# A change to a kernel

A Trainium2 kernel in Tile. Each change is traced through the code before it is run; then its result is given, and at the end why.

## The inputs

From the reference program:

~~~python
D_MODEL = 1024
BATCH = 1
SEQ = 1024
DEPTH = 1
A_HEAD_DIM = 64
A_WIDTH = D_MODEL // 2
A_HEADS = A_WIDTH // A_HEAD_DIM
CHUNK = 128
B_HEAD_DIM = 64
B_WIDTH = D_MODEL // 2
B_HEADS = B_WIDTH // B_HEAD_DIM
DILATED_PATTERNS = ((128, 1), (512, 4), (2048, 16))
BAND_BLOCK = 128
MIX_WIDTH = A_WIDTH + B_WIDTH
IN_COLS = 2 * A_WIDTH + 3 * B_WIDTH
N_EXPERTS = 32
TOP_K = 4
D_EXPERT = D_MODEL
SWIGLU_ALPHA = 1.702
SWIGLU_LIMIT = 7.0
MOE_BLOCK = 128
DN_ALPHA = (2 * DEPTH) ** 0.25
DN_BETA = (8 * DEPTH) ** -0.25
LN_EPS = 1e-5
kernel_name = "hybrid_sgu_dilated_attn_moe_deepnorm"
_first_inputs = setup_inputs
_narrow_inputs = setup_inputs
_drawn_inputs = setup_inputs
def setup_inputs(seed: int = 0) -> dict:
    key = jax.random.key(seed)
    ks = jax.random.split(key, 24)
    n = lambda i, shape: jax.random.normal(ks[i], shape, jnp.float32)
    L, D, E, F = DEPTH, D_MODEL, N_EXPERTS, D_EXPERT
    return {
        "x": n(0, (BATCH, SEQ, D)),
        "w_in": n(1, (L, D, IN_COLS)) * D ** -0.5,
        "sgu_w": n(2, (L, A_HEADS, CHUNK, CHUNK)) * CHUNK ** -0.5,
        "sgu_b": 1.0 + 0.02 * n(3, (L, A_HEADS, CHUNK)),
        "sgu_ln_g": 1.0 + 0.02 * n(4, (L, A_WIDTH)),
        "sgu_ln_b": 0.02 * n(5, (L, A_WIDTH)),
        "mix_norm_g": 1.0 + 0.02 * n(6, (L, MIX_WIDTH)),
        "w_out": n(7, (L, MIX_WIDTH, D)) * MIX_WIDTH ** -0.5 * DN_BETA,
        "ln1_g": 1.0 + 0.02 * n(8, (L, D)),
        "ln1_b": 0.02 * n(9, (L, D)),
        "w_router": n(10, (L, D, E)) * D ** -0.5,
        "b_router": 0.01 * n(11, (L, E)),
        "w_gate": n(12, (L, E, D, F)) * D ** -0.5,
        "b_gate": 0.01 * n(13, (L, E, F)),
        "w_up": n(14, (L, E, D, F)) * D ** -0.5,
        "b_up": 0.01 * n(15, (L, E, F)),
        "w_down": n(16, (L, E, F, D)) * F ** -0.5 * DN_BETA,
        "b_down": 0.01 * n(17, (L, E, D)),
        "ln2_g": 1.0 + 0.02 * n(18, (L, D)),
        "ln2_b": 0.02 * n(19, (L, D)),
    }
def setup_inputs(seed=0):
    import zlib
    import numpy as np
    out = dict(_first_inputs(seed))
    spreads = {}
    factors = {'sgu_b': 16.334,
     'sgu_ln_g': 24.293,
     'sgu_ln_b': 19.028,
     'mix_norm_g': 2.782,
     'b_router': 3.549,
     'b_gate': 22.644,
     'b_up': 33.251,
     'b_down': 8.0,
     'ln2_g': 8.482,
     'ln2_b': 8.272}
    for name, (base, spread) in spreads.items():
        noise = np.random.default_rng([zlib.crc32(name.encode()), seed]).standard_normal(out[name].shape)
        drawn = base * np.exp(spread * noise) if base else spread * noise
        out[name] = __import__('jax').numpy.asarray(drawn.astype(out[name].dtype))
    for name, factor in factors.items():
        out[name] = (out[name] * factor).astype(out[name].dtype)
    return out
def setup_inputs(seed=0):
    out = dict(_narrow_inputs(seed))
    wider = {'sgu_b': 3.96, 'sgu_ln_g': 3.68, 'sgu_ln_b': 4.17, 'ln2_g': 3.28, 'ln2_b': 3.28}
    for name, times in wider.items():
        mean = out[name].mean()
        out[name] = (mean + times * (out[name] - mean)).astype(out[name].dtype)
    return out
def setup_inputs(seed=0):
    import zlib
    import numpy as np
    out = dict(_drawn_inputs(seed))
    spreads = {}
    factors = {}
    for name, (base, spread) in spreads.items():
        noise = np.random.default_rng([zlib.crc32(name.encode()), seed]).standard_normal(out[name].shape)
        drawn = base * np.exp(spread * noise) if base else spread * noise
        out[name] = __import__('jax').numpy.asarray(drawn.astype(out[name].dtype))
    for name, factor in factors.items():
        out[name] = (out[name] * factor).astype(out[name].dtype)
    return out
~~~

## The kernel

This version passes the check below. Parts that the changes do not touch are left out, as marked.

~~~python
import math
from contextlib import ExitStack
import numpy as np
import concourse.bass as bass
import concourse.tile as tile
from concourse import mybir
from concourse.bass import ds
FT = mybir.dt.float32
FR = mybir.dt.float32r
BF = mybir.dt.bfloat16
I32 = mybir.dt.int32
U32 = mybir.dt.uint32
AF = mybir.ActivationFunctionType
OP = mybir.AluOpType
AX = mybir.AxisListType
PSUM = bass.MemoryType.PSUM
DRAM = bass.MemoryType.DRAM
T = 1024
D = 1024
P = 128
KT = D // P
NT = T // P
HEADS = 8
E = 32
TOPK = 4
SLOTS = 1152
DUMMY = 128
ALPHA = 2.0 ** 0.25
EPS = 1e-5
SWIGLU_ALPHA = 1.702
LIMIT = 7.0
GELU_C = math.sqrt(2.0 / math.pi)
# ... lines 33 to 40 stand in the diff
    j = np.arange(T)[None, :]
    d = (7 - j // P) * P + p - j % P
    mult = ((d <= 128).astype(np.float64) + ((d % 4 == 0) & (d <= 512)) + (d % 16 == 0)) * (d >= 0)
    tab = np.where(mult > 0, -np.log(np.maximum(mult, 1.0)), BIG)
    f = np.arange(P)[None, :]
    e64 = np.arange(64)[:, None]
    e32 = np.arange(E)[None, :]
    return {
        "c_tab": tab.astype(np.float32),
        "c_ident": (p == f).astype(np.float32),
        "c_le": (p <= f).astype(np.float32),
        "c_lt": (p < f).astype(np.float32),
        "c_dup": (e64 % E == e32).astype(np.float32),
        "c_ecol": np.arange(E, dtype=np.float32)[:, None],
        "c_caps": np.array(CAPS, np.float32)[:, None],
    }
def layer(tc, i, out, dbg=None):
    nc = tc.nc
    V, S, G, TE, SP = nc.vector, nc.scalar, nc.gpsimd, nc.tensor, nc.sync
    top = ExitStack()
    cp = top.enter_context(tc.tile_pool(name="consts", bufs=1))
    dp = top.enter_context(tc.tile_pool(name="scratch", bufs=1, space=DRAM))
    ab = dp.tile([8, P, T], FT, name="ab")
    hs = dp.tile([T + DUMMY, D], FT, name="hs")
    ys = dp.tile([T + DUMMY, D], FT, name="ys")
    table = dp.tile([E * SLOTS, 2], I32, name="table")
    def const(name, shape, src, dt=FT):
        t = cp.tile(shape, dt, name=name)
        G.dma_start(out=t, in_=src)
        return t
    ident = const("ident", [P, P], i["c_ident"])
# ... lines 72 to 74 left out
    perm = cp.tile([64, E], FT, name="perm")
    order = cp.tile([1, E], I32, name="order")
    ovf = cp.tile([1, 2 * MAXOV + 1], I32, name="ovf")
    def rsqrt(pool, v, n, tag):
        y = pool.tile([P, n], FT, name=tag + "_y", bufs=2)
        w = pool.tile([P, n], FT, name=tag + "_w", bufs=2)
        V.tensor_scalar(y.bitcast(I32), v.bitcast(I32), 1, None, op0=OP.arith_shift_right)
        V.tensor_scalar(y.bitcast(I32), y.bitcast(I32), -1, MAGIC, op0=OP.mult, op1=OP.add)
        for _ in range(3):
            V.tensor_tensor(w, y, y, op=OP.mult)
            V.scalar_tensor_tensor(w, w, -0.5, v, op0=OP.mult, op1=OP.mult)
            V.scalar_tensor_tensor(y, w, 1.5, y, op0=OP.add, op1=OP.mult)
        return y
    def split(hi, lo, src):
        S.activation(hi, src, AF.Copy)
        V.tensor_tensor(lo, src, hi.bitcast(FT), op=OP.subtract)
    def mm3(o, ah, al, bh, bl, start, stop):
        TE.matmul(o, ah, bh, start=start, stop=False)
        TE.matmul(o, ah, bl, start=False, stop=False)
        TE.matmul(o, al, bh, start=False, stop=stop)
# ... lines 95 to 97 left out
    with tc.tile_pool(name="a", bufs=1) as A, tc.tile_pool(name="ap", bufs=1, space=PSUM) as AP:
        xh, xl = [], []
        raw_of = {}
        def load_seg(g, s):
            off = {"q": 0, "k": 1024, "va": 2048, "vg": 3072, "u": 4096}[s]
            r = A.tile([P, KT, P], FT, name="raw", bufs=3)
            SP.dma_start(out=r, in_=i["w_in"][g][:, off:off + 1024])
            return r
        def load_w(g, s):
            r = load_seg(g, s)
            h = A.tile([P, KT, P], FR, name="wh", bufs=2)
            l = A.tile([P, KT, P], FR, name="wl", bufs=2)
            split(h, l, r)
            return h, l
        def load_v(g):
            h = A.tile([P, KT, 2, P], FR, name="vh")
            l = A.tile([P, KT, 2, P], FR, name="vl")
            for n, s in enumerate(("va", "vg")):
                r = load_seg(g, s)
                split(h[:, :, n, :], l[:, :, n, :], r)
            return h, l
        def load_x(k):
            r = A.tile([P, T], FT, name="raw", bufs=3)
# ... lines 121 to 130 left out
        G.dma_start(out=tab, in_=i["c_tab"])
        ws = A.tile([P, HEADS, P], FT, name="ws")
        G.dma_start(out=ws, in_=i["sgu_wT"])
        le = A.tile([P, P], FT, name="le")
        G.dma_start(out=le, in_=i["c_le"])
        V.tensor_tensor(ws, ws, le.unsqueeze(1).to_broadcast([P, HEADS, P]), op=OP.mult)
        lng = A.tile([P, 512], FT, name="lng")
        G.dma_start(out=lng, in_=i["sgu_ln_g"].to_broadcast([P, 512]))
        lnb = A.tile([P, 512], FT, name="lnb")
        G.dma_start(out=lnb, in_=i["sgu_ln_b"].to_broadcast([P, 512]))
# ... lines 141 to 193 left out
        def sgu(g, w):
            vn = vn_of.pop(g)
            at = A.tile([P, T], FT, name="t4", bufs=3)
            for half in range(2):
                u = A.tile([P, 512], FT, name="u2", bufs=2)
                gelu2(u, proj_T(w, half), [P, 512])
                ps = AP.tile([P, 4, P], FT, name="mm", bufs=2)
                for n in range(4):
                    for h in range(2):
                        TE.matmul(ps[h * 64:h * 64 + 64, n], vn[:, half * 4 + n, h * 64:h * 64 + 64],
                                  ws[:, g * 2 + h, :], start=True, stop=True)
                t = A.tile([P, 512], FT, name="t2", bufs=3)
                V.tensor_tensor(t.rearrange("p (n c) -> p n c", c=P), ps,
                                bs[:, g:g + 1, :].to_broadcast([P, 4, P]), op=OP.add)
                V.scalar_tensor_tensor(at[:, half * 512:half * 512 + 512], u, 0.5, t, op0=OP.mult, op1=OP.mult)
            add_sq(0, g, at)
        q_of, k_of = {}, {}
        def queries(g, w):
            qh = [A.tile([P, T], FR, name=f"qh{h}") for h in range(2)]
            ql = A.tile([P, T], FR, name="ql")
            for half in range(2):
                ps = proj_T(w, half)
                s = slice(half * 512, half * 512 + 512)
                for h in range(2):
                    c = slice(h * 64, h * 64 + 64)
                    for o in range(2):
                        S.activation(qh[h][o * 64:o * 64 + 64, s], ps[c], AF.Copy, scale=-0.125)
                    V.scalar_tensor_tensor(ql[c, s], ps[c], -0.125, qh[h][c, s].bitcast(FT),
                                           op0=OP.mult, op1=OP.subtract)
            q_of[g] = qh, ql
        def keys(g, w):
            ks = [A.tile([P, T], FR, name=f"ks{h}") for h in range(2)]
            for half in range(2):
                ps = proj_T(w, half)
                s = slice(half * 512, half * 512 + 512)
                for h in range(2):
                    c = slice(h * 64, h * 64 + 64)
                    o = slice(64 - h * 64, 128 - h * 64)
                    S.activation(ks[h][c, s], ps[c], AF.Copy)
                    V.tensor_tensor(ks[h][o, s], ps[c], ks[h][c, s].bitcast(FT), op=OP.subtract)
            k_of[g] = ks
        def attend(g):
            (qh, ql), ks, va = q_of[g], k_of[g], va_of[g]
            bt = A.tile([P, T], FT, name="t4", bufs=3)
            for qt in range(NT):
                n = (qt + 1) * P
                pts = []
                for h in range(2):
                    c = slice(h * 64, h * 64 + 64)
                    t = slice(qt * P, qt * P + P)
                    ps = AP.tile([P, T], FT, name="s", bufs=2)
                    for b in range(0, n, 512):
                        e = min(max(n, b + 256), b + 512)
                        TE.matmul(ps[:, b:e], qh[h][:, t], ks[h][:, b:e], start=True, stop=False)
                        TE.matmul(ps[:, b:e], ql[c, t], ks[h][c, b:e], start=False, stop=True)
                    pr = A.tile([P, T], FT, name="pr", bufs=2)
                    m = A.tile([P, 3], FT, name="m", bufs=4)
                    V.tensor_tensor_reduce(pr[:, :n], ps[:, :n], tab[:, T - n:], scale=1.0, scalar=3.0e38,
                                           op0=OP.add, op1=OP.min, accum_out=m[:, 0:1])
                    S.activation(pr[:, :n], pr[:, :n], AF.Exp, bias=m[:, 0:1], scale=-1.0, accum_out=m[:, 1:2])
                    V.reciprocal(m[:, 2:3], m[:, 1:2])
                    V.tensor_scalar(pr[:, :n], pr[:, :n], m[:, 2:3], None, op0=OP.mult)
                    pt = A.tile([P, T], FT, name="pt", bufs=3)
                    for b in range(0, n, 512):
                        e = min(n, b + 512)
                        tp = AP.tile([P, 512], FT, name="tp", bufs=1)
                        for o in range(b, e, P):
                            TE.transpose(tp[:, o - b:o - b + P], pr[:, o:o + P], ident)
                        S.activation(pt[:, b:e], tp[:, :e - b], AF.Copy)
                    pts.append(pt)
                po = AP.tile([P, P], FT, name="po", bufs=1)
                for kt in range(qt + 1):
                    for h in range(2):
                        TE.matmul(po[h * 64:h * 64 + 64], va[:, kt, h * 64:h * 64 + 64],
# ... lines 268 to 270 left out
        values(0, wv0)
        queries(0, load_w(0, "q"))
        keys(0, load_w(0, "k"))
        for g in range(1, 4):
            sgu(g - 1, load_w(g - 1, "u"))
            values(g, load_v(g))
            attend(g - 1)
            queries(g, load_w(g, "q"))
            keys(g, load_w(g, "k"))
        sgu(3, load_w(3, "u"))
        attend(3)
    with tc.tile_pool(name="b", bufs=1) as B, tc.tile_pool(name="bp", bufs=1, space=PSUM) as BP:
        zero = B.tile([P, D], FT, name="zero")
        V.memset(zero, 0.0)
        for scr in (hs, ys):
            for n in range(DUMMY // P):
                SP.dma_start(out=scr[T + n * P:T + (n + 1) * P], in_=zero)
        fill = B.tile([96, E * SLOTS // 96, 2], I32, name="fill")
        G.memset(fill, 0)
        G.iota(fill[:, :, 0:1].rearrange("p s c -> p (s c)"), pattern=[[0, E * SLOTS // 96 // DUMMY], [1, DUMMY]],
               base=T, channel_multiplier=0)
        SP.dma_start(out=table.rearrange("(p s) c -> p (s c)", p=96), in_=fill.rearrange("p s c -> p (s c)"))
        tok = B.tile([P, NT], I32, name="tok")
        G.iota(tok, pattern=[[P, NT]], base=0, channel_multiplier=1)
        ie_i = B.tile([P, E], I32, name="iei")
        G.iota(ie_i, pattern=[[1, E]], base=0, channel_multiplier=0)
        ie = B.tile([P, E], FT, name="ie")
        V.tensor_copy(ie, ie_i)
        lt = B.tile([P, P], FT, name="lt")
        G.dma_start(out=lt, in_=i["c_lt"])
        ltb = B.tile([P, P], BF, name="ltb")
        V.tensor_copy(ltb, lt)
        oneb = B.tile([P, P], BF, name="oneb")
        V.memset(oneb, 1.0)
        ones = B.tile([P, 2], FT, name="ones")
        V.memset(ones, 1.0)
        mg = B.tile([P, 8], FT, name="mg")
        G.dma_start(out=mg, in_=i["mix_g"])
        rows = {}
        for n, w in (("ln1_g", D), ("ln1_b", D), ("b_router", E)):
            rows[n] = B.tile([P, w], FT, name="r" + n)
# ... lines 312 to 317 stand in the diff
            SP.dma_start(out=r, in_=ab[k])
            w = B.tile([P, D], FT, name="wor", bufs=2)
            SP.dma_start(out=w, in_=i["w_out"][:, k, :])
            h = B.tile([P, T], FR, name=f"mh{k}")
            l = B.tile([P, T], FR, name=f"ml{k}")
            S.activation(h, r, AF.Copy, scale=mg[:, k:k + 1])
            V.scalar_tensor_tensor(l, r, mg[:, k:k + 1], h.bitcast(FT), op0=OP.mult, op1=OP.subtract)
            mh.append(h)
            ml.append(l)
            h = B.tile([P, D], FR, name=f"oh{k}")
            l = B.tile([P, D], FR, name=f"ol{k}")
            split(h, l, w)
            oh.append(h)
            ol.append(l)
        pss = BP.tile([P, 16, 2], FT, name="b", bufs=8)
        for x in range(2):
            for t in range(NT):
                TE.matmul(pss[:, x * NT + t, :], sq[x][:, t * P:t * P + P], ones, start=True, stop=True)
        ms = B.tile([P, 16], FT, name="ms")
        V.tensor_scalar(ms, pss[:, :, 0], 1.0 / 512, EPS, op0=OP.mult, op1=OP.add)
        rr = rsqrt(B, ms, 16, "rr")
        def mix(t):
            ps = [BP.tile([P, 512], FT, name="b", bufs=8) for _ in range(4)]
            c = slice(t * P, t * P + P)
            for x in range(2):
                for k in range(4):
                    for half in range(2):
                        d = slice(half * 512, half * 512 + 512)
                        mm3(ps[x * 2 + half], mh[x * 4 + k][:, c], ml[x * 4 + k][:, c],
                            oh[x * 4 + k][:, d], ol[x * 4 + k][:, d], k == 0, k == 3)
            return ps
        sels = []
        def norm_route(t, ps):
            xr = B.tile([P, D], FT, name="xr", bufs=2)
            SP.dma_start(out=xr, in_=i["x"][t * P:t * P + P])
            h = B.tile([P, D], FT, name="h", bufs=2)
            S.activation(xr, xr, AF.Copy, scale=ALPHA)
            st = B.tile([P, 2, 6], FT, name="st", bufs=2)
            for half in range(2):
                d = slice(half * 512, half * 512 + 512)
                V.scalar_tensor_tensor(xr[:, d], ps[half], rr[:, t:t + 1], xr[:, d], op0=OP.mult, op1=OP.add)
                V.scalar_tensor_tensor(xr[:, d], ps[2 + half], rr[:, NT + t:NT + t + 1], xr[:, d],
                                       op0=OP.mult, op1=OP.add)
                V.bn_stats(st[:, half], xr[:, d])
            mv = B.tile([P, 2], FT, name="mv", bufs=2)
            V.bn_aggr(mv, st)
            V.tensor_scalar(mv[:, 1:2], mv[:, 1:2], EPS, None, op0=OP.add)
            rs = rsqrt(B, mv[:, 1:2], 1, "rl")
            V.tensor_scalar(xr, xr, mv[:, 0:1], rs, op0=OP.subtract, op1=OP.mult)
# ... lines 367 to 375 stand in the diff
                for n in range(4):
                    k = q * 4 + n
                    TE.transpose(tp[:, n], h[:, k * P:k * P + P], ident)
                S.activation(hT[:, q * 4:q * 4 + 4], tp, AF.Copy)
            pl = BP.tile([P, P], FT, name="b", bufs=8)
            for k in range(KT):
                TE.matmul(pl[:E], wr[:, k, :], hT[:, k, :], start=k == 0, stop=k == KT - 1)
            lT = B.tile([E, P], FT, name="lT", bufs=2)
            V.tensor_copy(lT, pl[:E])
            pt = BP.tile([P, E], FT, name="b", bufs=8)
            TE.transpose(pt, lT, ident[:E, :E])
            lg = B.tile([P, E], FT, name="lg", bufs=2)
            V.tensor_tensor(lg, pt, rows["b_router"], op=OP.add)
            m8 = B.tile([P, 8], FT, name="m8", bufs=2)
            V.max(m8, lg)
            x8 = B.tile([P, 8], U32, name="x8", bufs=2)
            V.max_index(x8, m8, lg)
# ... lines 393 to 395 left out
            V.tensor_scalar(g4[:, 4:8], m8[:, :TOPK], m8[:, 0:1], None, op0=OP.subtract)
            den = B.tile([P, 2], FT, name="den", bufs=2)
            S.activation(g4[:, :4], g4[:, 4:8], AF.Exp, accum_out=den[:, 0:1])
            V.reciprocal(den[:, 1:2], den[:, 0:1])
            pay = B.tile([P, TOPK, 2], I32, name="pay", bufs=2)
            V.tensor_scalar(pay.bitcast(FT)[:, :, 1], g4[:, :4], den[:, 1:2], None, op0=OP.mult)
            V.tensor_copy(pay[:, :, 0], tok[:, t:t + 1].to_broadcast([P, TOPK]))
            sel = B.tile([P, 2, E], BF, name="sel", bufs=2)
            V.tensor_scalar(sel[:, 0], ie, xf[:, 0:1], None, op0=OP.is_equal)
            for j in range(1, TOPK):
                V.scalar_tensor_tensor(sel[:, 0], ie, xf[:, j:j + 1], sel[:, 0], op0=OP.is_equal, op1=OP.add)
            pp = BP.tile([P, E], FT, name="b", bufs=8)
            TE.matmul(pp, ltb, sel[:, 0], start=True, stop=t == 0)
            if t:
                TE.matmul(pp, oneb, sels[-1][:, 1], start=False, stop=True)
                V.tensor_tensor(sel[:, 1], sel[:, 0], sels[-1][:, 1], op=OP.add)
            else:
                V.tensor_copy(sel[:, 1], sel[:, 0])
            sels.append(sel)
            pos = B.tile([P, TOPK], FT, name="pos", bufs=2)
            junk = B.tile([P, E], FT, name="junk", bufs=2)
            for j in range(TOPK):
                V.scalar_tensor_tensor(junk, ie, xf[:, j:j + 1], pp, op0=OP.is_equal, op1=OP.mult,
                                       accum_out=pos[:, j:j + 1])
            dst = B.tile([P, TOPK], I32, name="dst", bufs=2)
            V.scalar_tensor_tensor(dst, xf, float(SLOTS), pos, op0=OP.mult, op1=OP.add)
            for j in range(TOPK):
                w = G.indirect_dma_start(
                    out=table, out_offset=bass.IndirectOffsetOnAxis(ap=dst[:, j:j + 1], axis=0),
                    in_=pay[:, j, :], in_offset=None)
# ... lines 426 to 431 stand in the diff
            nxt = mix(t + 1) if t + 1 < NT else None
            norm_route(t, prev)
            prev = nxt
        pc = BP.tile([P, E], FT, name="b", bufs=8)
        TE.matmul(pc, oneb, sels[-1][:, 1], start=True, stop=True)
        V.tensor_copy(cnt, pc[:64])
        key = B.tile([64, E], FT, name="key")
        V.scalar_tensor_tensor(key, pc[:64], float(E), ie[:64], op0=OP.mult, op1=OP.subtract)
        kc = B.tile([64, 4], FT, name="kc")
        jk = B.tile([64, E], FT, name="jk")
        V.scalar_tensor_tensor(jk, key, 1.0, dup, op0=OP.mult, op1=OP.mult, accum_out=kc[:, 0:1])
        V.tensor_scalar(jk, key, kc[:, 0:1], None, op0=OP.is_gt, op1=OP.add, accum_out=kc[:, 1:2])
        V.tensor_scalar(perm, ie[:64], kc[:, 1:2], None, op0=OP.is_equal)
        po = BP.tile([P, E], FT, name="b", bufs=8)
        TE.matmul(po[:1], ecol, perm[:E], start=True, stop=True)
# ... lines 447 to 450 left out
        V.scalar_tensor_tensor(jk[:E], cnt[:E], 1.0, dup[:E], op0=OP.mult, op1=OP.mult, accum_out=vc[:, 1:2])
        pr = BP.tile([E, 2], FT, name="b", bufs=8)
        TE.matmul(pr, perm[:E], vc[:, 0:2], start=True, stop=True)
        caps = B.tile([E, 1], FT, name="caps")
        G.dma_start(out=caps, in_=i["c_caps"])
        V.tensor_tensor(vc[:, 2:3], pr[:, 1:2], caps, op=OP.subtract)
        ij_i = B.tile([E, MAXOV], I32, name="iji")
        G.iota(ij_i, pattern=[[1, MAXOV]], base=0, channel_multiplier=0)
        ij = B.tile([E, MAXOV], FT, name="ij")
        V.tensor_copy(ij, ij_i)
        V.tensor_scalar(jk[:E, :8], ij[:, :8], 128.0, None, op0=OP.mult)
        V.tensor_scalar(jk[:E, 8:16], jk[:E, :8], vc[:, 2:3], None, op0=OP.is_lt, op1=OP.add, accum_out=vc[:, 3:4])
        pe = BP.tile([E, 2], FT, name="b", bufs=8)
        TE.matmul(pe, lt[:E, :E], vc[:, 3:5], start=True, stop=True)
        V.tensor_copy(vc[:, 5:6], pe[:, 0:1])
        V.tensor_tensor(vc[:, 6:7], vc[:, 5:6], vc[:, 3:4], op=OP.add)
        own = B.tile([E, MAXOV], FT, name="own")
        V.tensor_scalar(own, ij, vc[:, 5:6], None, op0=OP.is_ge)
        V.scalar_tensor_tensor(own, ij, vc[:, 6:7], own, op0=OP.is_lt, op1=OP.mult)
        vb = B.tile([E, 2], FT, name="vb")
        V.tensor_copy(vb[:, 0:1], pr[:, 0:1])
        V.scalar_tensor_tensor(vb[:, 1:2], vc[:, 5:6], -128.0, caps, op0=OP.mult, op1=OP.add)
        V.scalar_tensor_tensor(vb[:, 1:2], vb[:, 0:1], float(SLOTS), vb[:, 1:2], op0=OP.mult, op1=OP.add)
        px = BP.tile([1, 2, MAXOV], FT, name="b", bufs=8)
        for n in range(2):
            TE.matmul(px[:, n], vb[:, n:n + 1], own, start=True, stop=True)
        V.tensor_copy(ovf[:, 0:MAXOV], px[:, 0])
        V.scalar_tensor_tensor(ovf[:, MAXOV:2 * MAXOV], ij[:1], 128.0, px[:, 1], op0=OP.mult, op1=OP.add)
        pn = BP.tile([1, 2], FT, name="b", bufs=8)
        TE.matmul(pn, vc[:, 3:4], ones[:E], start=True, stop=True)
        V.tensor_copy(ovf[:, 2 * MAXOV:2 * MAXOV + 1], pn[:, 0:1])
        if dbg is not None and "table" in dbg:
            SP.dma_start(out=dbg["table"], in_=table)
            SP.dma_start(out=dbg["hs"], in_=hs)
            SP.dma_start(out=dbg["order"], in_=order)
            SP.dma_start(out=dbg["ovf"], in_=ovf)
    early.close()
    if dbg is not None and "table" in dbg:
        top.close()
# ... lines 490 to 509 stand in the diff
        V.memset(left, 0.0)
# ... lines 511 to 566 stand in the diff
            h = C.tile([P, 4, 512], FR, name="wh", bufs=3)
# ... lines 568 to 652 stand in the diff
    with tc.For_i(0, more, 1) as j:
        with tc.tile_pool(name="o", bufs=1) as O, tc.tile_pool(name="op", bufs=1, space=PSUM) as OPS:
            e = SP.value_load(ovf[0:1, ds(j, 1)], min_val=0, max_val=E - 1)
            row = SP.value_load(ovf[0:1, ds(j + MAXOV, 1)], min_val=0, max_val=E * SLOTS - P)
            tg = O.tile([P, 2], I32, name="tg")
            SP.dma_start(out=tg, in_=table[ds(row, P)])
# ... lines 659 to 667 stand in the diff
                for q in range(2):
                    tp = OPS.tile([P, 4, P], FT, name="b", bufs=8)
                    for n in range(4):
                        k = q * 4 + n
                        TE.transpose(tp[:, n], src[:, k * P:k * P + P], ident)
                    split(h[:, q * 4:q * 4 + 4], l[:, q * 4:q * 4 + 4], tp)
                return h, l
            def times(a, c0, cols):
                ps = OPS.tile([P, 512], FT, name="b", bufs=8)
                for kq in range(2):
                    raw = O.tile([P, 4, 512], FT, name="raw", bufs=3)
                    SP.dma_start(out=raw, in_=i["w_moe"][ds(e, 1), cols[kq]].rearrange("a p c -> p (a c)"))
                    h = O.tile([P, 4, 512], FR, name="wh", bufs=2)
                    l = O.tile([P, 4, 512], FR, name="wl", bufs=2)
                    split(h, l, raw)
                    for n in range(4):
                        k = kq * 4 + n
                        mm3(ps, a[0][:, k], a[1][:, k], h[:, n], l[:, n], k == 0, k == KT - 1)
                return ps
            xs = turned(x, "x")
            act = O.tile([P, D], FT, name="act")
            for half in range(2):
                d = slice(half * 512, half * 512 + 512)
                v = []
                for m in range(2):
                    ps = times(xs, e, [half * 4 + m, half * 4 + 2 + m])
                    t = O.tile([P, 512], FT, name="gu", bufs=2)
                    V.tensor_tensor(t, ps, bias[:, m, d], op=OP.add)
                    v.append(t)
                gu_chain(O, v[0], v[1], P, "t", act[:, d])
            as_ = turned(act, "a")
            o = O.tile([P, D], FT, name="out")
# ... lines 700 to 707 stand in the diff
        gb = []
        for n in ("ln2_g", "ln2_b"):
            t = Z.tile([P, D], FT, name="r" + n)
            G.dma_start(out=t, in_=i[n].to_broadcast([P, D]))
            gb.append(t)
        for t in range(NT):
            y = Z.tile([P, D], FT, name="y", bufs=8)
            SP.dma_start(out=y, in_=ys[t * P:t * P + P])
            st = Z.tile([P, 2, 6], FT, name="st", bufs=4)
# ... lines 717 to 720 left out
            V.tensor_scalar(mv[:, 1:2], mv[:, 1:2], EPS, None, op0=OP.add)
            rs = rsqrt(Z, mv[:, 1:2], 1, "r")
            V.tensor_scalar(y, y, mv[:, 0:1], rs, op0=OP.subtract, op1=OP.mult)
            V.tensor_tensor(y, y, gb[0], op=OP.mult)
            V.tensor_tensor(y, y, gb[1], op=OP.add)
            S.dma_start(out=out[t * P:t * P + P], in_=y)
    top.close()
def laid_out(i):
    x = i["x"][0]
    w = i["w_in"][0].reshape(KT, P, 5, 4, P)
    w = w[:, :, [2, 3, 4, 1, 0]].transpose(3, 1, 2, 0, 4)
    def chunks(m):
        m = m[0].reshape(E, 2, 4, P, 2, 512).transpose(4, 1, 0, 3, 2, 5)
        return m.reshape(2, 2, E, P, 2048)
    g, u, d = chunks(i["w_gate"]), chunks(i["w_up"]), chunks(i["w_down"])
    order = [m[h, q] for h in range(2) for q in range(2) for m in (g, u)]
    order += [d[h, q] for h in range(2) for q in range(2)]
    a = {
        "x": x,
        "xT": x.T.reshape(KT, P, T).transpose(1, 0, 2),
        "w_in": w.reshape(4, P, 5 * KT * P),
        "sgu_wT": i["sgu_w"][0].transpose(2, 0, 1),
        "sgu_b": i["sgu_b"][0].reshape(4, 2, P).transpose(1, 0, 2),
        "mix_g": i["mix_norm_g"][0].reshape(8, P).T,
# ... lines 745 to 751 stand in the diff
    a.update(constants())
    return {n: np.ascontiguousarray(v) for n, v in a.items()}
def kernel(**inputs):
    import concourse.bacc as bacc
    from concourse.bass_utils import run_bass_kernel_spmd
    nc = bacc.Bacc("TRN2", target_bir_lowering=False, num_devices=1)
    arrays, aps = {}, {}
    for n, a in laid_out({n: np.asarray(v) for n, v in inputs.items()}).items():
        arrays[f"in_{n}"] = a
        aps[n] = nc.dram_tensor(f"in_{n}", a.shape, mybir.dt.from_np(a.dtype), kind="ExternalInput").ap()
    out = nc.dram_tensor("out_0", (T, D), FT, kind="ExternalOutput").ap()
# ... lines 763 to 765 left out
    return r.results[0]["out_0"].reshape(1, T, D)
~~~

## The check

Each version is built for the chip and then run in the instruction-level simulator with its race detector on. The run must end, and the outputs must be finite and agree with the reference within bounds. A version can fail by a data race, a semaphore race, a deadlock, NaN or inf, wrong values, a read of memory that it has not written, or a refusal by the build. The simulator fills memory that was never written with NaN and refuses most reads of bytes that still belong to an earlier tile. Tile gives a tile its slot at its first write; tiles of one tag take their slots in the order in which the code first writes them, while other ready work may be reordered; a deadlock over slots is found when the kernel is built.

## Change 1, to the kernel above

~~~diff
--- before.py
+++ after.py
@@ -33,8 +33,8 @@
 GELU_K = 0.044715
 BIG = 1.0e30
 MAGIC = 0x5F3759DF
-CAPS = [256] * 5 + [192] * 11 + [128] * 15 + [64]
-ORDER = [r for pair in zip(range(16), range(31, 15, -1)) for r in pair]
+CAPS = [256, 240, 216, 208, 192, 184, 176, 168, 160, 152, 152, 144, 144, 140, 136] + [128] * 16 + [64]
+ORDER = [r for pair in zip(range(15), range(31, 16, -1)) for r in pair] + [16, 15]
 MAXOV = 64
 def constants():
     p = np.arange(P)[:, None]
@@ -312,6 +312,12 @@
             G.dma_start(out=rows[n], in_=i[n].to_broadcast([P, w]))
         wr = B.tile([P, KT, E], FT, name="wr")
         G.dma_start(out=wr, in_=i["w_router"])
+        br = B.tile([3 * E, D], FT, name="y", bufs=2)
+        for q in range(3):
+            G.dma_start(out=br[q * E:q * E + E], in_=i["b_down"])
+        bd = B.tile([3 * E, D], FR, name="bd")
+        S.activation(bd, br, AF.Copy)
+        V.tensor_tensor(bd[E:2 * E], br[E:2 * E], bd[E:2 * E].bitcast(FT), op=OP.subtract)
         mh, ml, oh, ol = [], [], [], []
         for k in range(8):
             r = B.tile([P, T], FT, name="ar", bufs=2)
@@ -367,9 +373,6 @@
             V.tensor_tensor(xr, xr, rows["ln1_g"], op=OP.mult)
             V.tensor_tensor(h, xr, rows["ln1_b"], op=OP.add)
             SP.dma_start(out=hs[t * P:t * P + P], in_=h)
-            y = B.tile([P, D], FT, name="y", bufs=2)
-            S.activation(y, h, AF.Copy, scale=ALPHA)
-            SP.dma_start(out=ys[t * P:t * P + P], in_=y)
             hT = B.tile([P, KT, P], FT, name="hT", bufs=2)
             for q in range(2):
                 tp = BP.tile([P, 4, P], FT, name="b", bufs=8)
@@ -426,6 +429,22 @@
                 for o in writes:
                     tc.declare_no_dep(w.ins, o.ins, reason="every slot is given once")
                 writes.append(w)
+            V.tensor_scalar(lg, lg, m8[:, 0:1], None, op0=OP.subtract)
+            S.activation(lg, lg, AF.Exp)
+            V.scalar_tensor_tensor(lg, lg, den[:, 1:2], sel[:, 0], op0=OP.mult, op1=OP.mult)
+            pg = BP.tile([E, P], FT, name="b", bufs=8)
+            TE.transpose(pg, lg, ident)
+            g3 = B.tile([3 * E, P], FR, name="g3", bufs=2)
+            S.activation(g3[0:E], pg, AF.Copy)
+            S.activation(g3[E:2 * E], pg, AF.Copy)
+            V.tensor_tensor(g3[2 * E:3 * E], pg, g3[0:E].bitcast(FT), op=OP.subtract)
+            y = B.tile([P, D], FT, name="y", bufs=2)
+            for half in range(2):
+                d = slice(half * 512, half * 512 + 512)
+                pb = BP.tile([P, 512], FT, name="b", bufs=8)
+                TE.matmul(pb, g3, bd[:, d], start=True, stop=True)
+                V.scalar_tensor_tensor(y[:, d], h[:, d], ALPHA, pb, op0=OP.mult, op1=OP.add)
+            SP.dma_start(out=ys[t * P:t * P + P], in_=y)
         writes = []
         prev = mix(0)
         for t in range(NT):
@@ -490,20 +509,20 @@
         return
     tv = table.rearrange("(e b p) c -> e b p c", e=E, p=P)
     def gu_chain(pool, gp, up, n, tag, dst, inside=False):
-        g = gp if inside else pool.tile([P, 512], FT, name=tag, bufs=4)
-        u = up if inside else pool.tile([P, 512], FT, name=tag, bufs=4)
-        s = pool.tile([P, 512], FT, name=tag, bufs=4)
+        g = gp if inside else pool.tile([P, 512], FT, name=tag, bufs=3)
+        u = up if inside else pool.tile([P, 512], FT, name=tag, bufs=3)
+        s = pool.tile([P, 512], FT, name=tag, bufs=3)
         V.tensor_scalar(g[:n], gp, LIMIT, None, op0=OP.min)
         S.activation(s[:n], g[:n], AF.Sigmoid, scale=SWIGLU_ALPHA)
         V.tensor_scalar(u[:n], up, -LIMIT, LIMIT, op0=OP.max, op1=OP.min)
         V.scalar_tensor_tensor(u[:n], u[:n], 1.0, g[:n], op0=OP.add, op1=OP.mult)
         V.tensor_tensor(dst[:n], u[:n], s[:n], op=OP.mult)
     with tc.tile_pool(name="c", bufs=1) as C, tc.tile_pool(name="cpsum", bufs=1, space=PSUM) as CP:
-        bhl = C.tile([64, 3, D], FR, name="bhl")
-        for n in range(3):
+        bhl = C.tile([64, 2, D], FR, name="bhl")
+        for n in range(2):
             br = C.tile([64, D], FT, name="raw", bufs=6)
             for q in range(2):
-                G.dma_start(out=br[q * E:q * E + E], in_=i["b_moe"][:, n * D:n * D + D])
+                G.dma_start(out=br[q * E:q * E + E], in_=i["b_gu"][:, n * D:n * D + D])
             S.activation(bhl[:, n], br, AF.Copy)
             V.tensor_tensor(bhl[E:64, n], br[E:64], bhl[E:64, n].bitcast(FT), op=OP.subtract)
         left = C.tile([64, P], FT, name="left")
@@ -511,56 +530,50 @@
         V.memset(left[:, 0:64], 1.0)
         onesr = C.tile([64, P], FT, name="onesr")
         V.memset(onesr, 1.0)
-        blocks = {}
-        class Block:
+        a1 = C.tile([P, KT, 256], FR, name="a1")
+        V.memset(a1.bitcast(FT), 0.0)
+        def bank(shape=(P, 512)):
+            return CP.tile(list(shape), FT, name="b", bufs=8)
+        class Job:
             pass
         def fetch(r):
-            cap = CAPS[r]
+            b = Job()
+            b.r, b.n = r, CAPS[r]
+            b.wide = b.n > P
             e = G.value_load(order[0:1, r:r + 1], min_val=0, max_val=E - 1)
-            nb = -(-cap // P)
+            nb = -(-b.n // P)
             tg = C.tile([P, nb, 2], I32, name="tg", bufs=4)
             G.dma_start(out=tg, in_=tv[ds(e, 1), 0:nb].rearrange("a b p c -> p (a b) c"))
-            res = []
-            for b in range(nb):
-                k = Block()
-                k.n = min(P, cap - b * P)
-                k.full = k.n == P
-                k.idx = tg[:k.n, b, 0:1]
-                k.gate = tg.bitcast(FT)[:k.n, b, 1:2]
-                k.x = C.tile([P, D], FT, name="xg", bufs=3)
+            if b.wide:
+                b.bias = C.tile([P, 16], FT, name="bias", bufs=2)
+                G.dma_start(out=b.bias, in_=i["b_guT"][ds(e, 1)].rearrange("a p c -> p (a c)"))
+            b.parts = []
+            for q in range(nb):
+                k = Job()
+                k.q, k.n = q, min(P, b.n - q * P)
+                k.idx = tg[:k.n, q, 0:1]
+                k.gate = tg.bitcast(FT)[:k.n, q, 1:2]
+                k.x = C.tile([P, D], FT, name="xg", bufs=2)
                 G.indirect_dma_start(out=k.x[:k.n], out_offset=None, in_=hs,
                                      in_offset=bass.IndirectOffsetOnAxis(ap=k.idx, axis=0))
-                res.append(k)
-            blocks[r] = res
-        def stationaries(k, src, tag, q):
-            n = k.n
-            tp = CP.tile([P, 4, n], FT, name="b", bufs=8)
+                b.parts.append(k)
+            return b
+        def turned(hi, lo, src, n):
+            tp = bank((P, 4, n))
             for j in range(4):
                 TE.transpose(tp[:, j], src(j), ident[:n, :n])
-            if k.full:
-                hi, lo = k.hl[tag][0][:, 4 * q:4 * q + 4], k.hl[tag][1][:, 4 * q:4 * q + 4]
-            else:
-                m = k.hl[tag][0]
-                hi, lo = m[:, 4 * q:4 * q + 4, 0:64], m[:, 4 * q:4 * q + 4, 64:128]
-            S.activation(hi, tp, AF.Copy)
-            V.tensor_tensor(lo, tp, hi.bitcast(FT), op=OP.subtract)
-        def room(k, tag, bufs):
-            if not hasattr(k, "hl"):
-                k.hl = {}
-            if k.full:
-                k.hl[tag] = [C.tile([P, KT, P], FR, name=tag + s, bufs=bufs) for s in "hl"]
-            else:
-                k.hl[tag] = [C.tile([P, KT, P], FR, name=tag + "p", bufs=2 if tag == "x" else 1)]
-        def prepare(r):
-            for k in blocks[r]:
-                room(k, "x", 3)
+            split(hi, lo, tp)
+        def prepare(b):
+            n = b.n
+            b.X = C.tile([P, KT, 2 * n], FR, name="xw" if b.wide else "xt", bufs=1 if b.wide else 2)
+            for k in b.parts:
                 for q in range(2):
-                    stationaries(k, lambda j: k.x[:k.n, (4 * q + j) * P:(4 * q + j + 1) * P], "x", q)
-                if k.full and k is not blocks[r][0]:
-                    k.oh = blocks[r][0].oh
-                    continue
-                k.oh = C.tile([64, P], FR, name="oh" if k.full else "ohp", bufs=3)
-                V.tensor_scalar(k.oh, onesr if k.full else left, perm[:, r:r + 1], None, op0=OP.mult)
+                    c = slice(4 * q, 4 * q + 4)
+                    turned(b.X[:, c, k.q * P:k.q * P + k.n], b.X[:, c, n + k.q * P:n + k.q * P + k.n],
+                           lambda j: k.x[:k.n, (4 * q + j) * P:(4 * q + j + 1) * P], k.n)
+            if not b.wide:
+                b.oh = C.tile([64, P], FR, name="oh", bufs=2)
+                V.tensor_scalar(b.oh, onesr if n == P else left, perm[:, b.r:b.r + 1], None, op0=OP.mult)
         def weights(e, c):
             raw = C.tile([P, 4, 512], FT, name="raw", bufs=6)
             SP.dma_start(out=raw, in_=i["w_moe"][ds(e, 1), c].rearrange("a p c -> p (a c)"))
@@ -568,85 +581,114 @@
             l = C.tile([P, 4, 512], FR, name="wl", bufs=3)
             split(h, l, raw)
             return h, l
-        def block_mm(ps, k, tag, w, kq, last):
-            m = k.hl[tag]
-            for j in range(4):
-                kk = kq * 4 + j
-                end = last and j == 3
-                if k.full:
-                    mm3(ps, m[0][:, kk], m[1][:, kk], w[0][:, j], w[1][:, j], False, end)
-                else:
-                    TE.matmul(ps, m[0][:, kk], w[0][:, j], start=False, stop=False)
-                    TE.matmul(ps, m[0][:, kk], w[1][:, j], start=False, stop=end)
-        def begin(k, n, half):
-            ps = CP.tile([P, 512], FT, name="b", bufs=8)
-            TE.matmul(ps, k.oh, bhl[:, n, half * 512:half * 512 + 512], start=True, stop=False)
-            return ps
-        def gate_up(r, e, half):
-            ps = {}
-            for kq in range(2):
-                for m in range(2):
-                    w = weights(e, half * 4 + kq * 2 + m)
-                    for bi, k in enumerate(blocks[r]):
-                        if kq == 0:
-                            ps[bi, m] = begin(k, m, half)
-                        block_mm(ps[bi, m], k, "x", w, kq, kq == 1)
-            for bi, k in enumerate(blocks[r]):
-                k.act = getattr(k, "act", {})
-                a = k.act[half] = C.tile([P, 512], FT, name="act", bufs=4)
-                g, u = ps[bi, 0], ps[bi, 1]
-                if not k.full:
-                    g2 = C.tile([P, 512], FT, name="t", bufs=4)
-                    u2 = C.tile([P, 512], FT, name="t", bufs=4)
-                    for o, p2 in ((g2, g), (u2, u)):
-                        S.activation(o[:64], p2[64:128], AF.Copy)
-                        V.tensor_tensor(o[:64], o[:64], p2[:64], op=OP.add)
-                    g, u = g2, u2
-                gu_chain(C, g[:k.n], u[:k.n], k.n, "t", a, not k.full)
-        def turn(r, half):
-            for k in blocks[r]:
-                if half == 0:
-                    room(k, "a", 2)
-                stationaries(k, lambda j: k.act[half][:k.n, j * P:j * P + P], "a", half)
-        def down(r, e):
-            for k in blocks[r]:
+        def folded(ps, n, lo):
+            t = C.tile([P, 512], FT, name="t", bufs=3)
+            S.activation(t[:n], ps[lo:lo + n], AF.Copy)
+            V.tensor_tensor(t[:n], t[:n], ps[:n], op=OP.add)
+            return t
+        def gate_up(b, e, half):
+            n, ps, v = b.n, [], []
+            for m in range(2):
+                p = bank()
+                TE.matmul(p, b.oh, bhl[:, m, half * 512:half * 512 + 512], start=True, stop=False)
+                for kq in range(2):
+                    h, l = weights(e, half * 4 + kq * 2 + m)
+                    for j in range(4):
+                        x, end = b.X[:, kq * 4 + j], kq == 1 and j == 3
+                        if n == P:
+                            mm3(p, x[:, :P], x[:, P:], h[:, j], l[:, j], False, end)
+                        else:
+                            TE.matmul(p, x, h[:, j], start=False, stop=False)
+                            TE.matmul(p, x, l[:, j], start=False, stop=end)
+                v.append(p if n == P else folded(p, n, 64))
+            b.act[half] = C.tile([P, 512], FT, name="act", bufs=3)
+            gu_chain(C, v[0][:n], v[1][:n], n, "t", b.act[half], n < P)
+        def gate_up_wide(b, e, half):
+            n, v = b.n, []
+            for m in range(2):
+                p = [bank() for _ in range(4)]
+                for kq in range(2):
+                    h, l = weights(e, half * 4 + kq * 2 + m)
+                    for f in range(4):
+                        c = slice(f * P, f * P + P)
+                        for j in range(4):
+                            k = kq * 4 + j
+                            TE.matmul(p[f][:, :2 * n], h[:, j, c], b.X[:, k], start=k == 0, stop=False)
+                            TE.matmul(p[f][:, :256], l[:, j, c], b.X[:, k, :256], start=False, stop=k == KT - 1)
+                t = C.tile([P, 1024], FT, name="tw", bufs=3)
+                for f in range(4):
+                    x2 = C.tile([P, 256], FT, name="sb", bufs=3)
+                    S.activation(x2[:, :n], p[f][:, n:2 * n], AF.Copy)
+                    c = m * 8 + half * 4 + f
+                    V.scalar_tensor_tensor(t[:, f * n:f * n + n], p[f][:, :n], b.bias[:, c:c + 1], x2[:, :n],
+                                           op0=OP.add, op1=OP.add)
+                t = t[:, :4 * n]
+                if m == 0:
+                    V.tensor_scalar(t, t, LIMIT, None, op0=OP.min)
+                    s = C.tile([P, 1024], FT, name="tw", bufs=3)[:, :4 * n]
+                    S.activation(s, t, AF.Sigmoid, scale=SWIGLU_ALPHA)
+                v.append(t)
+            g, u = v
+            V.tensor_scalar(u, u, -LIMIT, LIMIT, op0=OP.max, op1=OP.min)
+            V.scalar_tensor_tensor(u, u, 1.0, g, op0=OP.add, op1=OP.mult)
+            V.tensor_tensor(u, u, s, op=OP.mult)
+            u = u.rearrange("p (f n) -> p f n", f=4)
+            c = slice(half * 4, half * 4 + 4)
+            for k in b.parts:
+                o, w = k.q * P, k.n
+                split(k.A[:, c, 0:w], k.A[:, c, k.lo:k.lo + w], u[:, :, o:o + w])
+        def room(b):
+            b.act = {}
+            for k in b.parts:
+                k.lo = 64 if k.n <= 64 else P
+                k.A = a1 if k.q else C.tile([P, KT, 256], FR, name="a0", bufs=2)
+        def turn(b, half):
+            if not b.wide:
+                k = b.parts[0]
+                c = slice(half * 4, half * 4 + 4)
+                turned(k.A[:, c, 0:k.n], k.A[:, c, k.lo:k.lo + k.n],
+                       lambda j: b.act[half][:k.n, j * P:j * P + P], k.n)
+        def down(b, e):
+            for k in b.parts:
                 k.o = C.tile([P, D], FT, name="o", bufs=2)
             for half in range(2):
                 d = slice(half * 512, half * 512 + 512)
-                ps = {}
+                ps = [bank() for _ in b.parts]
                 for kq in range(2):
-                    w = weights(e, 8 + half * 2 + kq)
-                    for bi, k in enumerate(blocks[r]):
-                        if kq == 0:
-                            ps[bi] = begin(k, 2, half)
-                        block_mm(ps[bi], k, "a", w, kq, kq == 1)
-                for bi, k in enumerate(blocks[r]):
-                    if k.full:
-                        S.activation(k.o[:, d], ps[bi], AF.Copy, scale=k.gate)
-                    else:
-                        t = C.tile([P, 512], FT, name="t", bufs=4)
-                        S.activation(t[:64], ps[bi][64:128], AF.Copy)
-                        V.tensor_tensor(t[:64], t[:64], ps[bi][:64], op=OP.add)
-                        S.activation(k.o[:64, d], t[:64], AF.Copy, scale=k.gate)
-            for k in blocks.pop(r):
+                    h, l = weights(e, 8 + half * 2 + kq)
+                    for k, p in zip(b.parts, ps):
+                        for j in range(4):
+                            kk = kq * 4 + j
+                            a, first, end = k.A[:, kk], kk == 0, kk == KT - 1
+                            if k.lo == P:
+                                mm3(p[:k.n], a[:, :k.n], a[:, P:P + k.n], h[:, j], l[:, j], first, end)
+                            else:
+                                TE.matmul(p[:64 + k.n], a[:, :64 + k.n], h[:, j], start=first, stop=False)
+                                TE.matmul(p[:64 + k.n], a[:, :64 + k.n], l[:, j], start=False, stop=end)
+                for k, p in zip(b.parts, ps):
+                    S.activation(k.o[:k.n, d], p[:k.n] if k.lo == P else folded(p, k.n, 64)[:k.n], AF.Copy,
+                                 scale=k.gate)
+            for k in b.parts:
                 G.indirect_dma_start(out=ys, out_offset=bass.IndirectOffsetOnAxis(ap=k.idx, axis=0),
                                      in_=k.o[:k.n], in_offset=None, compute_op=OP.add)
-        fetch(ORDER[0])
-        prepare(ORDER[0])
+        b = fetch(ORDER[0])
+        prepare(b)
         last = None
         for n, r in enumerate(ORDER):
             e = SP.value_load(order[0:1, r:r + 1], min_val=0, max_val=E - 1)
-            if n + 1 < E:
-                fetch(ORDER[n + 1])
-            gate_up(r, e, 0)
+            nxt = fetch(ORDER[n + 1]) if n + 1 < E else None
+            room(b)
+            gu = gate_up_wide if b.wide else gate_up
+            gu(b, e, 0)
             if last is not None:
                 turn(last[0], 1)
                 down(*last)
-            if n + 1 < E:
-                prepare(ORDER[n + 1])
-            gate_up(r, e, 1)
-            turn(r, 0)
-            last = r, e
+            if nxt is not None:
+                prepare(nxt)
+            gu(b, e, 1)
+            turn(b, 0)
+            last = b, e
+            b = nxt
         turn(last[0], 1)
         down(*last)
     more = nc.values_load(ovf[0:1, 2 * MAXOV:2 * MAXOV + 1], min_val=0, max_val=MAXOV)
@@ -659,9 +701,9 @@
             x = O.tile([P, D], FT, name="x")
             G.indirect_dma_start(out=x, out_offset=None, in_=hs,
                                  in_offset=bass.IndirectOffsetOnAxis(ap=tg[:, 0:1], axis=0))
-            bias = O.tile([P, 3, D], FT, name="bias")
+            bias = O.tile([P, 2, D], FT, name="bias")
             SP.dma_start(out=bias.rearrange("p a c -> p (a c)"),
-                         in_=i["b_moe"][ds(e, 1)].to_broadcast([P, 3 * D]))
+                         in_=i["b_gu"][ds(e, 1)].to_broadcast([P, 2 * D]))
             def turned(src, tag):
                 h = O.tile([P, KT, P], FR, name=tag + "h")
                 l = O.tile([P, KT, P], FR, name=tag + "l")
@@ -700,8 +742,7 @@
             for half in range(2):
                 d = slice(half * 512, half * 512 + 512)
                 ps = times(as_, e, [8 + half * 2, 9 + half * 2])
-                V.tensor_tensor(o[:, d], ps, bias[:, 2, d], op=OP.add)
-                S.activation(o[:, d], o[:, d], AF.Copy, scale=tg.bitcast(FT)[:, 1:2])
+                S.activation(o[:, d], ps, AF.Copy, scale=tg.bitcast(FT)[:, 1:2])
             G.indirect_dma_start(out=ys, out_offset=bass.IndirectOffsetOnAxis(ap=tg[:, 0:1], axis=0),
                                  in_=o, in_offset=None, compute_op=OP.add)
     with tc.tile_pool(name="z", bufs=1) as Z:
@@ -745,7 +786,9 @@
         "w_out": i["w_out"][0].reshape(8, P, D).transpose(1, 0, 2),
         "w_router": i["w_router"][0].reshape(KT, P, E).transpose(1, 0, 2),
         "w_moe": np.stack(order, 1),
-        "b_moe": np.concatenate([i["b_gate"][0], i["b_up"][0], i["b_down"][0]], 1),
+        "b_gu": np.concatenate([i["b_gate"][0], i["b_up"][0]], 1),
+        "b_guT": np.concatenate([i["b_gate"][0], i["b_up"][0]], 1).reshape(E, 16, P).transpose(0, 2, 1),
+        "b_down": i["b_down"][0],
     }
     for n in ("sgu_ln_g", "sgu_ln_b", "ln1_g", "ln1_b", "ln2_g", "ln2_b", "b_router"):
         a[n] = i[n]
~~~

### Trace

1. Hunks, in the diff's order.
- CAPS and ORDER: new capacities, 15 pairs plus `[16, 15]`.
- Pool B setup: `br` on tag "y", and a new tile `bd` [96, 1024] FR.
- `norm_route`: the early `y` block goes. At the end `lg` is overwritten, and `pg`, `g3` (bufs=2), `y` and two `pb` banks are added.
- `gu_chain`: bufs 4 to 3.
- Pool C: `bhl` gets two planes; `a1`, `bias`, `xw`, `xt`, `tw`, `sb` and `a0` are new; wide experts run with tokens as the moving operand.
- Overflow loop: a two-plane `bias` and no down bias.
- `laid_out`: `b_gu`, `b_guT`, `b_down`.

2. CAPS and ORDER. The first list has 15 entries, then 16 of 128 and one 64: 32 in all. `zip(range(15), range(31, 16, -1))` gives 0,31,1,30,...,14,17; with 16,15 every rank occurs once. Overflow rows: cap 240 with 1024 tokens leaves 784, so 7 blocks, ending at 240+896 = 1136, within SLOTS = 1152. Any 128 consecutive filled slots name distinct dummy rows, since the fill pattern has period 128. This closes.

3. Down bias in the router. Rows of `bd` are hi, residual, hi; rows of `g3` are gate hi, gate hi, gate residual. The product over K = 96 is hi·hi + hi·lo + lo·hi. `lg` becomes exp(lg − max) · (1/den) · `sel[:, 0]`, which is the gate of each chosen expert and 0 elsewhere. `b_down` is in `laid_out`, and `bd` is written before use. Start partitions 0, 32 and 64 with 32 rows each are quadrant starts. The subtraction for `g3[2 * E:3 * E]` takes one PSUM and one SBUF input, within the one-PSUM-input limit of the Trainium skill's PSUM page. Values hold.

4. PSUM in pool B. `mix(t+1)` and `prev` hold four banks each, eight in all. `norm_route` first reads the four banks of `prev`, which frees them for `tp`, `pl`, `pt`, `pp`, `pg` and `pb`. `pp` is free after the `pos` loop. No cycle appears.

5. SBUF in pool B. Does the pool still fit with 5 KiB more? Bytes per partition of the printed large tiles:
- `mh`, `ml`, `oh`, `ol`: 32 tiles of 4096 = 131072.
- `zero` 4096; `fill` 384·2·4 = 3072; `rln1_g` and `rln1_b` 8192; `wr` 1024.
- `ar`, `wor`, `xr`, `h`, `y`, `hT`: six tags of 2 × 4096 = 49152.
- Sum before the change: 196608.
- New: `bd` 4096 and `g3` 2 × 512 = 1024. Sum: 201728. `br` adds nothing, being smaller than a "y" slot, and removing the early `y` frees nothing, because the same tag with two slots is used later.

6. What else is live with pool B. `sq[x][:, t * P:t * P + P]` is read there for x in 0..1 and t in 0..7, as stationary operand against FT `ones`. Its allocation is left out, but two 1024-column fp32 operands take 8192 bytes wherever they are allocated. That gives 209920. The constants pool prints `ident` 512, `perm` 128, `order` 128 and `ovf` 129·4 = 516, padded to 544: 1312 more, so 211232. The `dup`, `ecol` and `cnt` tiles are used, but their lines are left out.

7. Printed small tiles of pool B: `lT` 2 × 512 = 1024, `lt` 512, `ltb` 256, `oneb` 256, `lg` 256, `junk` 256, `sel` 2 × 128 = 256, `iei` 128, `ie` 128, `rb_router` 128, `key` 128, `jk` 128, `iji`, `ij` and `own` 256 each. That is 4224, giving 215456, with the rsqrt temporaries, `st`, `m8`, `pay`, `dst` and others still to add.

8. The limit. The Trainium skill's SBUF page gives 224 KiB active less 16 KiB of descriptor scratch, about 208 KiB, or 212992 bytes. 215456 exceeds it by 2464 before the rest. Without the 5120 new bytes the same count is 210336, leaving 2656 for the rest, so the passing kernel fits narrowly and the limit and count agree. Could slots be shared? `bd` is read in every `norm_route`, `g3` has its own tag, and the product matrices have distinct names (`mh0` to `ol7`), so each keeps its own place. Nothing in the hunk lowers another pool B tag. The sum does not fit.

9. SBUF in pool C, as a comparison. `bhl` 8192, `raw` 49152, `wh` and `wl` 49152, `left` and `onesr` 1024, `a1` 8192, `tg` and `bias` 256, `xg` 8192, `xw` 16384, `xt` 16384, `oh` 1024, `t` 6144, `act` 6144, `tw` 12288, `sb` 3072, `a0` 16384, `o` 8192: 210176. With about 1600 of constants it is 211776, some 1.2 KB below the limit. This pool was trimmed (bufs 4 to 3 for `t` and `act`, 3 to 2 for `xg`) and fits; pool B had no such trimming.

10. Wide path. For r = 0, n = 256, the first matmul covers 512 columns, one bank, and the second `p[f][:, :256]`. For r = 14, n = 136, the first covers 272 columns; columns 136..255 also receive l·lo, which belongs in the sum through `x2`. The `stop` flag covers only 256 columns; the skill's PSUM page says it has no observable effect on hardware. Bias column `m * 8 + half * 4 + f` matches the `b_guT` layout of 16 groups of 128.

11. `a1`. Rank 0 writes all 256 columns; a later part of 56 rows writes 0:56 and 64:120, and the matmul reads 0:120. Columns 56:64 are stale but finite, and output rows 56..63 are never read by `folded`. The memset goes through an FT view of an FR tile; the skill does not say whether a float32r operand must come from a float32r writer, so nothing rests on it.

12. Slots in pool C. `tw`: `t`, `s` and the second `t` make three; the next half's first tile waits for `g`, whose last reader is earlier. `t`: two folded tiles plus `s` make three. `a0`: the last job and the current one make two. `xw` with one slot is refilled only after the preceding wide job's last read, since a narrow job stands between. No deadlock shows.

13. Weighing. The arithmetic and slot orders hold on the printed lines. The one fault found is the space in pool B, enlarged by `bd` and `g3`, which exceeds about 208 KiB even without the smallest tiles. It is met at the build, on every schedule, before any value is computed. The remaining doubt is the exact usable limit and the unseen allocation lines. The forecast is a refusal for lack of SBUF space.

Verdict before the run: the build refuses it (chance of passing: 13 in 100).

### Result

The version was refused by the build.

~~~text
ValueError: Not enough space for pool "b" with 202.46875 kb per partition, max_allocated=0 in MemoryType.SB. There was 198.28125 kb per partition left
  Pool allocated at kernel.py:282
  line 807, in kernel: layer(tc, aps, out)
  line 768, in layer: top.close()
~~~

## Trying a fix

Steps 5 to 8 of the trace found this. Pool "b" asks 202.46875 kb where 198.28125 kb are left, so 4.1875 kb must go. The new `bd` and `g3` bring 5 kb. The second slots of "y" (4 kb) and `g3` (0.5 kb) can go without loss of values.

~~~diff
--- before.py
+++ after.py
@@ -313,5 +313,5 @@
         wr = B.tile([P, KT, E], FT, name="wr")
         G.dma_start(out=wr, in_=i["w_router"])
-        br = B.tile([3 * E, D], FT, name="y", bufs=2)
+        br = B.tile([3 * E, D], FT, name="y", bufs=1)
         for q in range(3):
             G.dma_start(out=br[q * E:q * E + E], in_=i["b_down"])
@@ -435,9 +435,9 @@
             pg = BP.tile([E, P], FT, name="b", bufs=8)
             TE.transpose(pg, lg, ident)
-            g3 = B.tile([3 * E, P], FR, name="g3", bufs=2)
+            g3 = B.tile([3 * E, P], FR, name="g3", bufs=1)
             S.activation(g3[0:E], pg, AF.Copy)
             S.activation(g3[E:2 * E], pg, AF.Copy)
             V.tensor_tensor(g3[2 * E:3 * E], pg, g3[0:E].bitcast(FT), op=OP.subtract)
-            y = B.tile([P, D], FT, name="y", bufs=2)
+            y = B.tile([P, D], FT, name="y", bufs=1)
             for half in range(2):
                 d = slice(half * 512, half * 512 + 512)
~~~

The pool falls by 4.5 kb to 197.96875 kb, 0.3125 kb under the space left. Each `y` waits for the store of the one before, and each `g3` for two earlier matmuls, so no cycle of slots arises. What the refusal may have hidden remains: pool "c" fits by only about 1 kb on the printed tiles, and the memset of `a1` through an FT view may meet a float32r rule of the build. Chance of passing: 73 in 100.

The patched version passed the check.

The run confirms that the pool now fits and that the slot orders, pool "c" and the memset of `a1` meet no refusal; it was not made on a chip. The patch cures the fault. "Each `y` waits for the store of the one before" is false for the first, which waits for the reads of `br`. The first `g3` has no earlier matmuls to wait for; the sentence holds from the second on.

## Why change 1 failed

The deciding rule is that the builder reserves a pool whole: without `offset=`, every tag's slots count at once, and the total must fit in what remains per partition, whatever the order of the instructions. The refusal gives the two numbers that this rule compares: what the pool needs and what is left. Before the change the pool needed 5120 bytes less, 202208 against 203040, so only 832 bytes of room protected these lines.

On a chip. The build refuses this version, so no program exists and nothing reaches a chip.

The trace in hindsight. The forecast was right, and by the real cause. Steps 5 to 8 decided it. The sum of 201728 for large tiles plus 4224 for small ones recounts to 205952; the pool's full 207328 bytes leave 1376 for the tiles that step 7 named as unadded.

Step 5 has one false reason: `br` "being smaller than a "y" slot". It takes 4096 bytes per partition, exactly a slot; the conclusion that it adds nothing holds.

Step 6 rested on left-out lines for `sq` and the constants. The result settles the doubt in step 13: 203040 bytes were left for the pool. The partial excess of 2464 in step 8 became 4288 in full. The first build stopped there; the patched version passed, which bears out the fit of pool C in step 9 and the absence of a deadlock in step 12, and agrees with steps 10 and 11 on the values.

To carry over. When a change adds tags, slots or larger tiles to a nearly full pool, however short-lived the tiles are, add up that pool in bytes per partition, and count a removed use of a tag as a saving only if no other use keeps its slots at the same size.
